# A change to a kernel

A Trainium2 kernel in Tile. Each change is traced through the code before it is run; then its result is given, and at the end why.

## The inputs

From the reference program:

~~~python
D_MODEL = 1024
BATCH = 1
SEQ = 256
DEPTH = 2
HEAD_DIM = 64
DSA_HEADS = 4
IDX_HEADS = 4
IDX_DIM = 32
DSA_TOPK = 256
MOBA_HEADS = 4
MOBA_BLOCK = 256
MOBA_TOPK = 3
MOBA_Q_CHUNK = 32
MLA_HEADS = 4
MLA_Q_LORA = 384
MLA_KV_LORA = 256
MLA_NOPE = 64
MLA_ROPE = 32
MLA_V = 64
ROPE_THETA = 10000.0
DIL_PATTERNS = ((128, 1), (512, 4), (2048, 16))
DIL_GROUPS = 3
DIL_HEADS = 4
N_BRANCH = 4
BRANCH_WIDTH = 4 * HEAD_DIM
D_FF = 2816
REL_BUCKETS = 32
REL_MAX_DIST = 2048
N_BIAS_HEADS = DSA_HEADS + MOBA_HEADS + DIL_GROUPS * DIL_HEADS
Q_BLOCK = 128
RMS_EPS = 1e-6
IN_SPLITS = (
    DSA_HEADS * HEAD_DIM,
    HEAD_DIM,
    HEAD_DIM,
    IDX_HEADS * IDX_DIM,
    IDX_DIM,
    IDX_HEADS,
    3 * MOBA_HEADS * HEAD_DIM,
    MLA_Q_LORA,
    MLA_KV_LORA,
    MLA_ROPE,
    3 * DIL_GROUPS * DIL_HEADS * HEAD_DIM,
    N_BRANCH * D_MODEL,
)
IN_WIDTH = sum(IN_SPLITS)
IN_OFFSETS = tuple(int(o) for o in np.cumsum(IN_SPLITS)[:-1])
_drawn_inputs = setup_inputs
def setup_inputs(seed: int = 0) -> dict:
    key = jax.random.key(seed)
    ks = jax.random.split(key, 17)
    def nrm(k, shape, scale):
        return scale * jax.random.normal(k, shape, jnp.float32)
    def gain(k, shape):
        return 1.0 + 0.05 * jax.random.normal(k, shape, jnp.float32)
    return {
        'x': nrm(ks[0], (BATCH, SEQ, D_MODEL), 1.0),
        'norm_gain': gain(ks[1], (DEPTH, 3, D_MODEL)),
        'w_in': nrm(ks[2], (DEPTH, D_MODEL, IN_WIDTH), D_MODEL ** -0.5),
        'b_gate': nrm(ks[3], (DEPTH, N_BRANCH, D_MODEL), 0.02),
        'qk_gain_a': gain(ks[4], (DEPTH, 2, HEAD_DIM)),
        'qk_gain_b': gain(ks[5], (DEPTH, 2, HEAD_DIM)),
        'qk_gain_c': gain(ks[6], (DEPTH, 2, MLA_NOPE + MLA_ROPE)),
        'qk_gain_d': gain(ks[7], (DEPTH, 2, HEAD_DIM)),
        'mla_norm_q': gain(ks[8], (DEPTH, MLA_Q_LORA)),
        'w_mla_uq': nrm(ks[9], (DEPTH, MLA_Q_LORA, MLA_HEADS * (MLA_NOPE + MLA_ROPE)), MLA_Q_LORA ** -0.5),
        'mla_norm_kv': gain(ks[10], (DEPTH, MLA_KV_LORA)),
        'w_mla_ukv': nrm(ks[11], (DEPTH, MLA_KV_LORA, MLA_HEADS * (MLA_NOPE + MLA_V)), MLA_KV_LORA ** -0.5),
        'w_branch': nrm(ks[12], (DEPTH, N_BRANCH, BRANCH_WIDTH, D_MODEL), BRANCH_WIDTH ** -0.5),
        'w_out': nrm(ks[13], (DEPTH, D_MODEL, D_MODEL), D_MODEL ** -0.5),
        'rel_bias': nrm(ks[14], (N_BIAS_HEADS, REL_BUCKETS), 0.5),
        'w_ffn_in': nrm(ks[15], (DEPTH, 2, D_MODEL, 2 * D_FF), D_MODEL ** -0.5),
        'w_ffn_out': nrm(ks[16], (DEPTH, 2, D_FF, D_MODEL), D_FF ** -0.5),
    }
def setup_inputs(seed=0):
    import zlib
    import numpy as np
    out = dict(_drawn_inputs(seed))
    spreads = {}
    factors = {'b_gate': 8.0,
     'qk_gain_a': 4.371,
     'qk_gain_b': 4.525,
     'qk_gain_c': 4.498,
     'qk_gain_d': 4.639,
     'mla_norm_q': 6.624,
     'mla_norm_kv': 3.935}
    for name, (base, spread) in spreads.items():
        noise = np.random.default_rng([zlib.crc32(name.encode()), seed]).standard_normal(out[name].shape)
        drawn = base * np.exp(spread * noise) if base else spread * noise
        out[name] = jnp.asarray(drawn.astype(out[name].dtype))
    for name, factor in factors.items():
        out[name] = (out[name] * factor).astype(out[name].dtype)
    return out
~~~

## The kernel

This version passes the check below. Parts that the changes do not touch are left out, as marked.

~~~python
from contextlib import ExitStack, contextmanager
import numpy as np
import concourse.bass as bass
import concourse.tile as tile
from concourse import mybir
from concourse._compat import with_exitstack
F32 = mybir.dt.float32
F32R = mybir.dt.float32r
AF = mybir.ActivationFunctionType
ALU = mybir.AluOpType
AX = mybir.AxisListType
PSUM = bass.MemoryType.PSUM
D = 1024
T = 256
NT = 2
DEPTH = 2
KC = 8
DFF = 2816
NFF = DFF // 128
INW = 8388
G0 = 4292
EPS = 1e-6
NEG = -1e30
CUT = -3e38
ORD = (1, 2, 0, 3)
GONE = -3.4028234663852886e38
NLINE = 21
LLEN = 384
TOPK = 64
def constants():
# ... lines 31 to 51 left out
    rope = np.concatenate([np.cos(ang), np.sin(ang)], axis=1).astype(np.float32)
    return {
        "onehot": onehot,
        "dmask": mask,
# ... lines 56 to 59 left out
def tile_trunk(ctx: ExitStack, tc: tile.TileContext, a: dict, out: bass.AP):
    nc = tc.nc
    const = ctx.enter_context(tc.tile_pool(name="const", bufs=1))
    raw_p = ctx.enter_context(tc.tile_pool(name="raw", bufs=5))
    hi_p = ctx.enter_context(tc.tile_pool(name="hi", bufs=3))
    lo_p = ctx.enter_context(tc.tile_pool(name="lo", bufs=3))
    h_p = ctx.enter_context(tc.tile_pool(name="h", bufs=1))
    wk = ctx.enter_context(tc.tile_pool(name="wk", bufs=2))
    sm = ctx.enter_context(tc.tile_pool(name="sm", bufs=4))
    dr = ctx.enter_context(tc.tile_pool(name="dr", bufs=1, space=bass.MemoryType.DRAM))
    pa = ctx.enter_context(tc.tile_pool(name="pa", bufs=1, space=PSUM))
    pm = ctx.enter_context(tc.tile_pool(name="pm", bufs=2, space=PSUM))
    pt = ctx.enter_context(tc.tile_pool(name="pt", bufs=2, space=PSUM))
    def f(ap):
        return ap.bitcast(F32)
    x = const.tile([128, NT, D], F32, name="x")
    def load_x(i):
        nc.sync.dma_start(out=x[:, i, :], in_=a["x"][0, i * 128:(i + 1) * 128, :])
    load_x(0)
    ident = const.tile([128, 128], F32, name="ident")
    nc.gpsimd.dma_start(out=ident[:], in_=a["ident"])
    ones = const.tile([128, 128], F32, name="ones")
    nc.vector.memset(ones[:], 1.0)
    gn = const.tile([128, DEPTH * 3, KC], F32, name="gn")
    rows = wk.tile([DEPTH * 3 * KC, 128], F32, name="rows", tag="av")
    nc.scalar.dma_start(out=rows[:], in_=a["norm_gain"].rearrange("l n (c p) -> (l n c) p", p=128))
    gp = pt.tile([128, 512], F32, name="pt", tag="pt")
    nc.tensor.transpose(gp[:, :DEPTH * 3 * KC], rows[:], ident[:DEPTH * 3 * KC, :DEPTH * 3 * KC])
    nc.vector.tensor_copy(gn[:].rearrange("p n c -> p (n c)"), gp[:, :DEPTH * 3 * KC])
    neg_half = const.tile([128, 16], F32, name="neg_half")
    nc.vector.memset(neg_half[:], -0.5)
    def rsqrt_mean(ss, n, count, by=None):
        ms = sm.tile([128, 16], F32, name="ms", tag="ms")
        nc.vector.tensor_scalar(out=ms[:, :n], in0=ss[:, :n], scalar1=1.0 / count, scalar2=EPS,
                                op0=ALU.mult, op1=ALU.add)
        rs = sm.tile([128, 16], F32, name="rs", tag="rs")
        nc.gpsimd.tensor_tensor(rs[:, :n], ms[:, :n], neg_half[:, :n], op=ALU.pow)
        if by is not None:
            nc.vector.tensor_scalar(out=rs[:, :n], in0=rs[:, :n], scalar1=by, scalar2=None, op0=ALU.mult)
        return rs
    def norm(l, n):
        hh = h_p.tile([128, KC, T], F32R, name="hh", tag="hh")
        hl = h_p.tile([128, KC, T], F32R, name="hl", tag="hl")
        rs = sm.tile([128, 16], F32, name="rt", tag="rt", bufs=2)
        rb = wk.tile([128, T], F32, name="rb", tag="rb", bufs=1)
        def main(i):
            xg = []
            for q in range(2):
                ps = pt.tile([128, 4, 128], F32, name="pt", tag="pt")
                for c in range(4):
                    nc.tensor.transpose(ps[:, c, :], x[:, i, (4 * q + c) * 128:(4 * q + c + 1) * 128], ident[:])
                xg.append(wk.tile([128, 4, 128], F32, name="xg", tag="pT"))
                g = gn[:, 3 * l + n, 4 * q:4 * q + 4].rearrange("p (c o) -> p c o", o=1)
                nc.vector.tensor_tensor(xg[q][:], ps[:], g.to_broadcast([128, 4, 128]), op=ALU.mult)
                nc.scalar.copy(hh[:, 4 * q:4 * q + 4, i * 128:i * 128 + 128], xg[q][:])
            for q in range(2):
                o = (slice(None), slice(4 * q, 4 * q + 4), slice(i * 128, i * 128 + 128))
                nc.vector.tensor_tensor(hl[o], xg[q][:], f(hh[o]), op=ALU.subtract)
        def stats(i):
            ss = sm.tile([128, 16], F32, name="ss", tag="ss")
            for h in range(2):
                junk = wk.tile([128, 512], F32, name="junk", tag="e", bufs=3)
                nc.scalar.activation(out=junk[:], in_=x[:, i, h * 512:(h + 1) * 512], func=AF.Square,
                                     scale=D ** -0.5, accum_out=ss[:, h:h + 1])
            ms = sm.tile([128, 16], F32, name="ms", tag="ms")
            nc.vector.scalar_tensor_tensor(out=ms[:, 0:1], in0=ss[:, 0:1], scalar=EPS, in1=ss[:, 1:2],
                                           op0=ALU.add, op1=ALU.add)
            nc.gpsimd.tensor_tensor(rs[:, i:i + 1], ms[:, 0:1], neg_half[:, 0:1], op=ALU.pow)
        def rows():
            for i in range(NT):
                dg = wk.tile([128, 128], F32, name="dg", tag="av")
                nc.vector.tensor_scalar(out=dg[:], in0=ident[:], scalar1=rs[:, i:i + 1], scalar2=None, op0=ALU.mult)
                ps = pt.tile([128, 128], F32, name="pt", tag="pt")
                nc.tensor.matmul(ps[:], lhsT=ones[:], rhs=dg[:], start=True, stop=True)
                nc.scalar.copy(rb[:, i * 128:(i + 1) * 128], ps[:])
        return main, stats, (hh, hl, rs, rb, rows)
    def raw_tile(name="raw"):
        return raw_p.tile([128, 2048], F32, name=name, tag="raw")
    NB = {"br": 2, "xn": 2}
    own = [("whi", "wlo", i) for i in range(3)]
    late = own + [("dq", "dk")]
    ends = late + [("br", "br"), ("xn", "xn")]
    wide = own + [("cq", "ck"), ("dq", "dk"), ("dv", "bqk"), ("aqk", "br"), ("xn", "xn")]
    used = {}
    def split(src, slots=own, eng=None):
        k, m = src.shape[1], src.shape[2]
        key = min(slots, key=lambda k: used.get(k, 0))
        ht, lt = key[:2]
        used[key] = max(used.values(), default=0) + 1
        if ht == "whi":
            hi = hi_p.tile([128, 1024], F32R, name="whi", tag="whi")
            lo = lo_p.tile([128, 1024], F32R, name="wlo", tag="wlo")
        else:
            hi = wk.tile([128, 1024], F32R, name="whi", tag=ht, bufs=NB.get(ht, 1))
            lo = wk.tile([128, 1024], F32R, name="wlo", tag=lt, bufs=NB.get(lt, 1))
        hv = hi[:, :k * m].rearrange("p (k m) -> p k m", k=k)
        lv = lo[:, :k * m].rearrange("p (k m) -> p k m", k=k)
        nc.scalar.copy(hv, src)
        (eng or nc.vector).tensor_tensor(lv, src, f(hv), op=ALU.subtract)
        return hv, lv
    def mm3(ps, lh, ll, rh, rl, start, stop):
        nc.tensor.matmul(ps, lhsT=lh, rhs=rh, start=start, stop=False)
        nc.tensor.matmul(ps, lhsT=lh, rhs=rl, start=False, stop=False)
        nc.tensor.matmul(ps, lhsT=ll, rhs=rh, start=False, stop=stop)
    pinned = (mybir.EngineType.PE, mybir.EngineType.Activation, mybir.EngineType.DVE)
    @contextmanager
    def in_order():
        traced = nc.cur_bb.bb.instructions
        n = len(traced)
        yield
        last = {}
        for ins in traced[n:]:
            e = ins.engine
            if e not in pinned:
                continue
            if e in last:
                tc.add_manual_dep(ins, last[e].name,
                                  mybir.DependencyInfo(mybir.DependencyClass.NoSync, mybir.DependencyReason.DATA),
                                  reason="in_order")
            last[e] = ins
    def ffn(l, s, nxt=None, aside=None):
# ... lines 181 to 184 left out
        def pair_tile():
            p = wk.tile([128, 2, T], F32R, name="act", tag="tg", bufs=6)
            return p[:, 0], p[:, 1]
        def load_up(j):
            rv = []
            for g in range(2):
                rv.append(raw_tile()[:].rearrange("p (k n) -> p k n", k=KC))
                c0 = g * DFF + j * 256
                if early:
                    for q in range(2):
                        nc.sync.dma_start(out=rv[g][:, 4 * q:4 * q + 4], in_=wi[:, 4 * q:4 * q + 4, c0:c0 + 256])
                        if j == g == q == 0:
                            load_x(1)
                else:
                    nc.sync.dma_start(out=rv[g], in_=wi[:, :, c0:c0 + 256])
            return rv
        def first(j):
            rv, w = load_up(j), []
            slots = wide if j or not s else ends
            def one(g, q):
                w.append(split(rv[g][:, 4 * q:4 * q + 4, :], slots, nc.gpsimd if j == 0 and (l or s) else None))
            return w, [lambda g=g, q=q: one(g, q) for g in range(2) for q in range(2)]
        def up_first(j, w):
            for c in range(2):
                act[2 * j + c] = pair_tile()
            for i in range(NT):
                t = slice(i * 128, (i + 1) * 128)
                ps = pm.tile([128, 2, T], F32, name="pm", tag="pm")
                for g in range(2):
                    for k in range(KC):
                        wh, wl = w[2 * g + k // 4]
                        mm3(ps[:, g, :], hh[:, k, t], hl[:, k, t], wh[:, k % 4, :], wl[:, k % 4, :],
                            k == 0, k == KC - 1)
                    if i == 0:
                        yield
                sl = wk.tile([128, T], F32, name="sl", tag="sl")
                nc.scalar.activation(out=sl[:], in_=ps[:, 0, :], func=AF.Silu, scale=rs[:, i:i + 1])
                av = wk.tile([128, T], F32, name="av", tag="av")
                nc.vector.scalar_tensor_tensor(out=av[:], in0=ps[:, 1, :], scalar=rs[:, i:i + 1], in1=sl[:],
                                               op0=ALU.mult, op1=ALU.mult)
                if j == i == 0:
                    while todo:
                        todo.pop(0)()
                pst = pt.tile([128, 4, 128], F32, name="pt", tag="pt")
                for c in range(2):
                    nc.tensor.transpose(pst[:, c, :], av[:, c * 128:(c + 1) * 128], ident[:])
                for c in range(2):
                    ah, al = act[2 * j + c]
                    nc.scalar.copy(ah[:, t], pst[:, c, :])
                    nc.vector.tensor_tensor(al[:, t], pst[:, c, :], f(ah[:, t]), op=ALU.subtract)
        def up(j, rv):
            for c in range(2):
                ps = pm.tile([128, 2, T], F32, name="pm", tag="pm")
                for g in range(2):
                    wh, wl = split(rv[g][:, :, c * 128:(c + 1) * 128], wide)
                    for k in range(KC):
                        mm3(ps[:, g, :], wh[:, k, :], wl[:, k, :], hh[:, k, :], hl[:, k, :],
                            k == 0, k == KC - 1)
                z = wk.tile([128, 2, T], F32, name="z", tag="pT")
                nc.vector.tensor_tensor(z[:], ps[:], rb[:].rearrange("p (o t) -> p o t", o=1)
                                        .to_broadcast([128, 2, T]), op=ALU.mult)
                sl = wk.tile([128, T], F32, name="sl", tag="sl")
                nc.scalar.activation(out=sl[:], in_=z[:, 0, :], func=AF.Silu)
                av = wk.tile([128, T], F32, name="av", tag="av")
                nc.vector.tensor_tensor(av[:], z[:, 1, :], sl[:], op=ALU.mult)
                ah, al = pair_tile()
                nc.scalar.copy(ah, av[:])
                nc.gpsimd.tensor_tensor(al, av[:], f(ah), op=ALU.subtract)
                act[2 * j + c] = (ah, al)
        wcur = {}
        last = []
        def grow(i):
            for h in range(2):
                xs = x[:, i, h * 512:(h + 1) * 512]
                nc.vector.scalar_tensor_tensor(out=xs, in0=acc[2 * i + h][:], scalar=0.5, in1=xs,
                                               op0=ALU.mult, op1=ALU.add)
                if nxt is None:
                    nc.sync.dma_start(out=out[0, i * 128:(i + 1) * 128, h * 512:(h + 1) * 512], in_=xs)
        def down_w(m):
            if m % 2 == 0:
                wcur["raw"] = raw_tile()[:].rearrange("p (m n) -> p m n", m=2)
                nc.sync.dma_start(out=wcur["raw"], in_=wo[:, m:m + 2, :])
            return split(wcur["raw"][:, m % 2:m % 2 + 1, :], wide)
        def down(m, w, i):
            wh, wl = w
            ah, al = act[m]
            for h in range(2):
                t = slice(i * 128, (i + 1) * 128)
                n = slice(h * 512, (h + 1) * 512)
                mm3(acc[2 * i + h][:], ah[:, t], al[:, t], wh[:, 0, n], wl[:, 0, n], m == 0, m == NFF - 1)
        w0, todo = first(0)
        w1, more = first(1)
        todo += more
        hh, hl, rs, rb, rows = yield todo
        yield from up_first(0, w0)
        rows()
        acc = [pa.tile([128, 512], F32, name=f"acc{j}", tag=f"a{j}") for j in range(4)]
        for j in range(1, NFF // 2):
            if j < 2:
                for _ in up_first(j, w1):
                    pass
            else:
                up(j, load_up(j))
            if aside and j == 3:
                aside()
            for m in ((2 * j - 4, 2 * j - 3) if j > 1 else ()):
                w = down_w(m)
                for i in range(NT):
                    down(m, w, i)
        for m in range(NFF - 4, NFF):
            last.append((m, down_w(m)))
        join(lambda: [down(m, w, 0) for m, w in last], lambda: grow(0),
             [lambda m=m, w=w: down(m, w, 1) for m, w in last], lambda: grow(1), nxt, 4)
    def join(rows0, grow0, tail, grow1, nxt, early):
        if nxt is None:
# ... lines 300 to 303 left out
            grow1()
            return
        block, l, n = nxt
        todo = next(block)
        for _ in range(early):
            todo.pop(0)()
        with in_order():
            rows0()
            grow0()
            main, stats, h = norm(l, n)
            tail[0]()
            main(0)
            todo.pop(0)()
            for t in tail[1:]:
                t()
            grow1()
            block.send(h)
            main(1)
            todo.pop(0)()
            stats(0)
            next(block)
            stats(1)
    bias = const.tile([128, NLINE, T], F32, name="bias")
    gT = const.tile([128, 96], F32, name="gT")
    rope = const.tile([128, NT, 32], F32, name="rope")
    gc = const.tile([128, 2, DEPTH, 96], F32, name="gc")
    def setup():
        oh = wk.tile([32, LLEN], F32, name="oh", tag="xn")
        tc.keep_in_program_order(nc.scalar.dma_start(out=oh[:], in_=a["onehot"]))
        rb = wk.tile([32, 32], F32, name="rb", tag="sl")
        nc.vector.memset(rb[:], 0.0)
        tc.keep_in_program_order(nc.scalar.dma_start(out=rb[0:20, :], in_=a["rel_bias"]))
        dm = wk.tile([NLINE, LLEN], F32, name="dm", tag="e", bufs=3)
        tc.keep_in_program_order(nc.scalar.dma_start(out=dm[:], in_=a["dmask"]))
        ps = pt.tile([128, 512], F32, name="pt", tag="pt")
        nc.tensor.transpose(ps[:32, :32], rb[:], ident[:32, :32])
        rbt = wk.tile([32, 32], F32, name="rbt", tag="av")
        nc.vector.tensor_copy(rbt[:], ps[:32, :32])
        ps = pt.tile([128, 512], F32, name="pt", tag="pt")
        nc.tensor.matmul(ps[:NLINE, :LLEN], lhsT=rbt[:, :NLINE], rhs=oh[:], start=True, stop=True)
        line = wk.tile([NLINE, LLEN], F32, name="line", tag="e", bufs=3)
        nc.vector.tensor_tensor(line[:], ps[:NLINE, :LLEN], dm[:], op=ALU.add)
        ld = dr.tile([NLINE, LLEN], F32, name="ld")
        tc.keep_in_program_order(nc.sync.dma_start(out=ld[:], in_=line[:]))
        rep = dr.tile([NLINE, 128, LLEN], F32, name="rep")
        rv = rep[:]
        lv = ld[:]
        src = bass.AP(tensor=lv.tensor, offset=lv.offset, ap=[[LLEN, NLINE], [0, 128], [1, LLEN]])
        tc.keep_in_program_order(nc.sync.dma_start(out=rep[:], in_=src))
        src = bass.AP(tensor=rv.tensor, offset=rv.offset + 127, ap=[[LLEN - 1, 128], [128 * LLEN, NLINE], [1, T]])
        tc.keep_in_program_order(nc.sync.dma_start(out=bias[:], in_=src))
        def load(dst, src):
            tc.keep_in_program_order(nc.scalar.dma_start(out=dst, in_=src))
# ... lines 357 to 361 left out
        gr = wk.tile([96, 128], F32, name="gr", tag="sl")
# ... lines 363 to 369 left out
        ps = pt.tile([128, 512], F32, name="pt", tag="pt")
        nc.tensor.transpose(ps[:, :96], gr[:], ident[:96, :96])
        nc.vector.tensor_copy(gT[:], ps[:, :96])
        nc.vector.tensor_scalar(out=gT[:, 0:64], in0=gT[:, 0:64], scalar1=0.5, scalar2=None, op0=ALU.mult)
# ... lines 374 to 379 left out
    def head_rsqrt(v, nh, w, by=None):
        sq = wk.tile([128, 512], F32, name="sq", tag="e", bufs=3)
        sv = sq[:, :nh * w].rearrange("p (h c) -> p h c", c=w)
        nc.scalar.activation(out=sv, in_=v, func=AF.Square, scale=1.0 if by is None else by)
        ss = sm.tile([128, 16], F32, name="ss", tag="ss")
        nc.vector.tensor_reduce(out=ss[:, :nh], in_=sv, axis=AX.X, op=ALU.add)
        return rsqrt_mean(ss, nh, w, by)
    def bc(r, n, w):
        return r[:, :n].rearrange("p (h o) -> p h o", o=1).to_broadcast([128, n, w])
    def mixer(l, nxt):
        wi = a["w_in"][l].rearrange("(k p) n -> p k n", p=128)
        turn = [0]
        def gcol(j, qk):
            c = 64 + 4 * j + 2 * l + qk
            return gT[:, c:c + 1]
        def tiles():
            turn[0] += 2
            return [pa.tile([128, 512], F32, name="zp", tag=f"a{(turn[0] + i) % 4}") for i in range(NT)]
        def weights(c0, n, slots=own, pool=()):
            for q in range(2):
                rv = raw_tile()[:, :4 * n].rearrange("p (k n) -> p k n", k=4)
                nc.sync.dma_start(out=rv, in_=wi[:, 4 * q:4 * q + 4, c0:c0 + n])
                for e in range(2):
                    yield split(rv[:, 2 * e:2 * e + 2, :], slots, nc.gpsimd if 2 * q + e in pool else None)
        def part(ps, n, i, e, w):
            t = slice(i * 128, (i + 1) * 128)
            wh, wl = w
            for k in range(2):
                kk = 2 * e + k
                mm3(ps[:, :n], hh[:, kk, t], hl[:, kk, t], wh[:, k, :], wl[:, k, :], kk == 0, kk == KC - 1)
        def project(c0, n, use, pool=(), w=None):
            ps = tiles()
            for e, w in enumerate(w or weights(c0, n, own, pool)):
                for i in range(NT):
                    part(ps[i], n, i, e, w)
            for i in range(NT):
                use(i, ps[i])
        g0, g1 = weights(804, 512, wide, (0, 1, 2, 3)), weights(0, 384, wide)
        w0, w1 = [], []
        todo = [lambda: w0.append(next(g0))] * 4 + [lambda: w1.append(next(g1))] * 4
        hh, hl, rt, rb, rows = yield todo
        ps0 = tiles()
        for i in range(NT):
            for e in range(4):
                part(ps0[i], 512, i, e, w0[e])
                if i == 0 and e % 2:
                    yield
            if i == 0:
                while todo:
                    todo.pop(0)()
        rows()
        def transposed(dst, src, i, ncol, gain=None):
            done = 0
            while done < ncol:
                n = min(4, ncol - done)
                ps = pt.tile([128, 4, 128], F32, name="pt", tag="pt")
                for c in range(n):
                    nc.tensor.transpose(ps[:, c, :], src[:, (done + c) * 128:(done + c + 1) * 128], ident[:])
                o = dst[:, done:done + n, i * 128:(i + 1) * 128]
                if gain is None:
                    nc.scalar.copy(o, ps[:, :n])
                else:
                    nc.scalar.activation(out=o, in_=ps[:, :n], func=AF.Copy, scale=gain)
                done += n
        def heads(i, ps, c0, nh, dst, gain):
            v = ps[:, c0:c0 + nh * 64].rearrange("p (h c) -> p h c", c=64)
            rs = head_rsqrt(v, nh, 64, rt[:, i:i + 1])
            zn = wk.tile([128, 512], F32, name="zn", tag="pT")
            nc.vector.tensor_tensor(zn[:, :nh * 64].rearrange("p (h c) -> p h c", c=64), v, bc(rs, nh, 64),
                                    op=ALU.mult)
            transposed(dst, zn, i, nh // 2, gain)
        def values(i, ps, c0, nh, dst, h0=0):
            v = ps[:, c0:c0 + nh * 64].rearrange("p (h c) -> p h c", c=64)
            nc.vector.tensor_scalar(out=dst[:, i, h0:h0 + nh, 0:64], in0=v, scalar1=rt[:, i:i + 1], scalar2=None,
                                    op0=ALU.mult)
        def value_tile(name, nh):
            v = wk.tile([128, NT, nh, 65], F32, name=name, tag=name, bufs=1)
            nc.gpsimd.memset(v[:, :, :, 64:65], 1.0)
            return v
        def new(name, n, rows=128):
            return wk.tile([rows, n, T], F32, name=name, tag=name, bufs=1)
        brh, brl = {}, {}
        def softmax_pv(i, logits, pv, o, h):
            mx = sm.tile([128, 16], F32, name="mx", tag="mx")
            e = wk.tile([128, 768], F32, name="e", tag="e", bufs=3)
            off = 0
            for j, (ps, b) in enumerate(logits):
                n = int(np.prod(ps.shape[1:]))
                ev = e[:, off:off + n]
                if len(ps.shape) == 3:
                    ev = ev.rearrange("p (g s) -> p g s", g=ps.shape[1])
                nc.vector.tensor_tensor_reduce(out=ev, in0=ps, in1=b, scale=1.0, scalar=CUT, op0=ALU.add,
                                               op1=ALU.max, accum_out=mx[:, j:j + 1])
                off += n
            nm = sm.tile([128, 16], F32, name="nm", tag="nm")
# ... lines 475 to 477 left out
            p = e
            nc.scalar.activation(out=p[:, :off], in_=e[:, :off], func=AF.Exp, bias=nm[:, 0:1])
            nb = off // 128
            pT = wk.tile([128, 6, 128], F32, name="pT", tag="pT")
            done = 0
            while done < nb:
                n = min(4, nb - done)
                ps = pt.tile([128, 4, 128], F32, name="pt", tag="pt")
                for c in range(n):
                    nc.tensor.transpose(ps[:, c, :], p[:, (done + c) * 128:(done + c + 1) * 128], ident[:])
                if h % 2:
                    nc.scalar.copy(pT[:, done:done + n, :], ps[:, :n, :])
                else:
                    nc.vector.tensor_copy(pT[:, done:done + n, :], ps[:, :n, :])
                done += n
            for j in range(nb):
                nc.tensor.matmul(o[:, h, :], lhsT=pT[:, j, :], rhs=pv(j), start=j == 0, stop=j == nb - 1)
        def finish(n, i, o):
            rz = sm.tile([128, 16], F32, name="rz", tag="rz")
            nc.vector.reciprocal(out=rz[:, :4].rearrange("p (h o) -> p h o", o=1), in_=o[:, :, 64:65])
            y = wk.tile([128, 256], F32, name="bo", tag="sl")
            nc.vector.tensor_tensor(y[:].rearrange("p (h c) -> p h c", c=64), o[:, :, 0:64], bc(rz, 4, 64),
                                    op=ALU.mult)
            if n not in brh:
                br = wk.tile([128, 2, 2, T], F32R, name="br", tag="br")
                brh[n], brl[n] = br[:, 0], br[:, 1]
            ps = pt.tile([128, 4, 128], F32, name="pt", tag="pt")
            for c in range(2):
                nc.tensor.transpose(ps[:, c, :], y[:, c * 128:(c + 1) * 128], ident[:])
            s = (slice(None), slice(None), slice(i * 128, i * 128 + 128))
            nc.scalar.copy(brh[n][s], ps[:, :2, :])
            nc.vector.tensor_tensor(brl[n][s], ps[:, :2, :], f(brh[n][s]), op=ALU.subtract)
        def pair(t, h):
            return t[64 * (h % 2):64 * (h % 2) + 64, h // 2, :]
        aqk, bqk = new("aqk", 4), new("bqk", 4)
        aq, ak, iq = aqk[:, 0:2], aqk[:, 2:3], aqk[:, 3:4]
        bq, bk = bqk[:, 0:2], bqk[:, 2:4]
        av = value_tile("av_a", 1)
        ik = new("ik", 1)
        iw = wk.tile([128, NT, 4], F32, name="iw", tag="iw", bufs=1)
        bv = value_tile("bv", 4)
        def use_a(i, ps):
            v = ps[:, 0:320].rearrange("p (h c) -> p h c", c=64)
            rs = head_rsqrt(v, 5, 64, rt[:, i:i + 1])
            zn = wk.tile([128, 512], F32, name="zn", tag="pT")
            zv = zn[:].rearrange("p (h c) -> p h c", c=64)
            nc.vector.tensor_tensor(zv[:, 0:5], v, bc(rs, 5, 64), op=ALU.mult)
            nc.gpsimd.tensor_copy(zv[:, 5:6], zv[:, 4:5])
            transposed(aq, zn, i, 2, gcol(0, 0))
            transposed(ak, zn[:, 256:384], i, 1, gcol(0, 1))
            values(i, ps, 320, 1, av)
        def use_ib(i, ps):
            zi = wk.tile([128, 256], F32, name="zi", tag="e", bufs=3)
            r = rt[:, i:i + 1]
            nc.vector.tensor_scalar(out=zi[:, 0:128], in0=ps[:, 0:128], scalar1=r, scalar2=None, op0=ALU.mult)
            nc.vector.tensor_scalar(out=zi[:, 128:256].rearrange("p (r c) -> p r c", r=4),
                                    in0=ps[:, 128:160].rearrange("p (o c) -> p o c", o=1).to_broadcast([128, 4, 32]),
                                    scalar1=r, scalar2=None, op0=ALU.mult)
            nc.vector.tensor_scalar(out=iw[:, i, :], in0=ps[:, 160:164], scalar1=r, scalar2=0.5, op0=ALU.mult,
                                    op1=ALU.mult)
            transposed(iq, zi, i, 1)
            transposed(ik, zi[:, 128:256], i, 1)
            heads(i, ps, 164, 4, bq, gcol(1, 0))
        def use_b(i, ps):
            heads(i, ps, 0, 4, bk, gcol(1, 1))
            values(i, ps, 256, 4, bv)
# ... lines 544 to 548 left out
        def indexer():
            for i in range(NT):
                n = 128 * (i + 1)
                o = 256 - n
                sc = wk.tile([128, T], F32, name="sc", tag=f"sc{i}", bufs=1)
                for h in range(4):
                    hp = slice(32 * h, 32 * h + 32)
                    ps = pt.tile([128, 512], F32, name="pt", tag="pt")
                    nc.tensor.matmul(ps[:, :n], lhsT=iq[hp, 0, i * 128:(i + 1) * 128], rhs=ik[hp, 0, :n],
                                     start=True, stop=True, tile_position=(32 * h, 0))
                    rl = wk.tile([128, T], F32, name="rl", tag="sl")
                    nc.scalar.activation(out=rl[:, :n], in_=ps[:, :n], func=AF.Relu, scale=32.0 ** -0.5)
                    if h == 0:
                        nc.vector.tensor_scalar(out=sc[:, :n], in0=rl[:, :n], scalar1=iw[:, i, 0:1], scalar2=None,
                                                op0=ALU.mult)
                    else:
                        nc.vector.scalar_tensor_tensor(out=sc[:, :n], in0=rl[:, :n], scalar=iw[:, i, h:h + 1],
                                                       in1=sc[:, :n], op0=ALU.mult, op1=ALU.add)
                    yield
                nc.vector.tensor_tensor(sc[:, :n], sc[:, :n], bias[:, 20, o:], op=ALU.add)
                for _ in range(TOPK // 8):
                    m8 = sm.tile([128, 16], F32, name="m8", tag="m8")
                    nc.vector.max(out=m8[:, :8], in_=sc[:, :n])
                    nc.vector.match_replace(out=sc[:, :n], in_to_replace=m8[:, :8], in_values=sc[:, :n],
                                            imm_value=GONE)
                    yield
                nc.vector.tensor_scalar(out=sc[:, :n], in0=sc[:, :n], scalar1=GONE, scalar2=NEG,
                                        op0=ALU.not_equal, op1=ALU.mult)
                sel[i] = sc
                yield
        cqh, cql = (wk.tile([128, 3, T], F32R, name="cqs", tag="xn") for _ in range(2))
        cks = wk.tile([128, 2, 2, T], F32R, name="cks", tag="br")
        ckh, ckl = cks[:, 0], cks[:, 1]
        kr = wk.tile([128, NT, 32], F32, name="kr", tag="kr", bufs=1)
        def latent(i, ps, w, hi, lo, g0):
            sq = wk.tile([128, 512], F32, name="sq", tag="e", bufs=3)
            ss = sm.tile([128, 16], F32, name="ss", tag="ss")
            nc.scalar.activation(out=sq[:, :w], in_=ps[:, :w], func=AF.Square, scale=rt[:, i:i + 1],
                                 accum_out=ss[:, 0:1])
            rs = rsqrt_mean(ss, 1, w, rt[:, i:i + 1])
            zn = wk.tile([128, 512], F32, name="zn", tag="pT")
            nc.vector.tensor_scalar(out=zn[:, :w], in0=ps[:, :w], scalar1=rs[:, 0:1], scalar2=None, op0=ALU.mult)
            pst = pt.tile([128, 4, 128], F32, name="pt", tag="pt")
            for c in range(w // 128):
                nc.tensor.transpose(pst[:, c, :], zn[:, c * 128:(c + 1) * 128], ident[:])
            t = slice(i * 128, (i + 1) * 128)
            for c in range(w // 128):
                g = gT[:, g0 + c:g0 + c + 1]
                nc.scalar.activation(out=hi[:, c, t], in_=pst[:, c, :], func=AF.Copy, scale=g)
                nc.vector.scalar_tensor_tensor(out=lo[:, c, t], in0=pst[:, c, :], scalar=g, in1=f(hi[:, c, t]),
                                               op0=ALU.mult, op1=ALU.subtract)
        def use_cq(i, ps):
            latent(i, ps, 384, cqh, cql, 76 + 3 * l)
        def use_ckv(i, ps):
            latent(i, ps, 256, ckh, ckl, 82 + 2 * l)
            nc.vector.tensor_scalar(out=kr[:, i, :], in0=ps[:, 256:288], scalar1=rt[:, i:i + 1], scalar2=None,
                                    op0=ALU.mult)
        project(1316, 384, use_cq)
        project(1700, 288, use_ckv)
        cq = wk.tile([96, 4, T], F32, name="cq", tag="cq", bufs=1)
        ck = wk.tile([96, 4, T], F32, name="ck", tag="ck", bufs=1)
        cv = value_tile("cv", 4)
        def rope_heads(i, v, g, dst):
            rs = head_rsqrt(v, 4, 96)
            zn = wk.tile([128, 512], F32, name="zn", tag="pT")
            z = zn[:, :384].rearrange("p (h c) -> p h c", c=96)
            nc.vector.tensor_tensor(z, v, bc(rs, 4, 96), op=ALU.mult)
            gb = g.rearrange("p (o c) -> p o c", o=1).to_broadcast([128, 4, 96])
            nc.vector.tensor_tensor(z, z, gb, op=ALU.mult)
            cs = rope[:, i, 0:16].rearrange("p (o c) -> p o c", o=1).to_broadcast([128, 4, 16])
            sn = rope[:, i, 16:32].rearrange("p (o c) -> p o c", o=1).to_broadcast([128, 4, 16])
            ro = wk.tile([128, 4, 4, 16], F32, name="ro", tag="av")
            x1, x2 = z[:, :, 64:80], z[:, :, 80:96]
# ... lines 622 to 625 left out
            nc.vector.tensor_tensor(x1, ro[:, 0], ro[:, 1], op=ALU.subtract)
            nc.vector.tensor_tensor(x2, ro[:, 2], ro[:, 3], op=ALU.add)
            pst = pt.tile([128, 4, 128], F32, name="pt", tag="pt")
            for h in range(4):
                nc.tensor.transpose(pst[:96, h, :], z[:, h, :], ident[:])
            nc.scalar.copy(dst[:, :, i * 128:(i + 1) * 128], pst[:96])
        def lora():
# ... lines 633 to 640 left out
            for i in range(NT):
                t = slice(i * 128, (i + 1) * 128)
                ps = pm.tile([128, 512], F32, name="pm", tag="pm")
                for k in range(3):
                    mm3(ps[:, :384], cqh[:, k, t], cql[:, k, t], uqh[k], uql[k], k == 0, k == 2)
                qv = ps[:, :384].rearrange("p (h c) -> p h c", c=96)
                rope_heads(i, qv, gc[:, 0, l, :], cq)
                ps = pm.tile([128, 512], F32, name="pm", tag="pm")
                for k in range(2):
                    mm3(ps[:], ckh[:, k, t], ckl[:, k, t], ukh[:, k, :], ukl[:, k, :], k == 0, k == 1)
                pv = ps[:].rearrange("p (h c) -> p h c", c=128)
                kf = wk.tile([128, 4, 96], F32, name="kf", tag="e", bufs=3)
                nc.vector.tensor_copy(kf[:, :, 0:64], pv[:, :, 0:64])
                nc.gpsimd.tensor_copy(kf[:, :, 64:96],
                                      kr[:, i, :].rearrange("p (o c) -> p o c", o=1).to_broadcast([128, 4, 32]))
                nc.vector.tensor_copy(cv[:, i, :, 0:64], pv[:, :, 64:128])
                rope_heads(i, kf[:], gc[:, 1, l, :], ck)
        dq, dk = new("dq", 6), new("dk", 6)
        project(1988, 512, lambda i, ps: heads(i, ps, 0, 8, dq[:, 0:4], gcol(2, 0)))
        def use_dqk(i, ps):
            heads(i, ps, 0, 4, dq[:, 4:6], gcol(2, 0))
            heads(i, ps, 256, 4, dk[:, 0:2], gcol(2, 1))
        project(2500, 512, use_dqk)
        project(3012, 512, lambda i, ps: heads(i, ps, 0, 8, dk[:, 2:6], gcol(2, 1)))
        lora()
        dv = value_tile("dv", 12)
        project(3524, 512, lambda i, ps: values(i, ps, 0, 8, dv))
        project(4036, 256, lambda i, ps: values(i, ps, 0, 4, dv, 8))
        def s_tile():
            turn[0] += 1
            return pa.tile([128, 512], F32, name="sl", tag=f"a{turn[0] % 3}")[:]
        def att_tile(n, i, one):
            o = pa.tile([128, 4, 65], F32, name="ov", tag="a3")
            for h in range(4):
                one(i, h, o)
            finish(n, i, o)
        def plain(q_of, k_of, v, vh, bias_of):
            def one(i, h, o):
                n = 128 * (i + 1)
                ps = s_tile()
                nc.tensor.matmul(ps[:, :n], lhsT=q_of(h)[:, i * 128:(i + 1) * 128], rhs=k_of(h)[:, :n],
                                 start=True, stop=True)
                softmax_pv(i, [(ps[:, :n], bias_of(i, h)[:, :n])], lambda j: v[:, j, vh(h), :], o, h)
            return one
        def bias_a(i, h):
            n = 128 * (i + 1)
            b = wk.tile([128, T], F32, name="ba", tag="sl")
            nc.gpsimd.tensor_tensor(b[:, :n], bias[:, h, 256 - n:], sel[i][:, :n], op=ALU.add)
            return b
# ... lines 690 to 716 left out
        yts = [wk.tile([128, 4, T], F32, name="yt", tag="xn") for _ in range(2)]
        def gates(n, beside=()):
            beside = iter(beside)
            for q in range(4):
# ... lines 721 to 723 left out
                ps = pm.tile([128, 2, T], F32, name="pm", tag="pm")
# ... lines 725 to 730 left out
                t = wk.tile([128, 2, T], F32, name="tg", tag="tg", bufs=6)
# ... lines 732 to 737 left out
        def merge(n, tg, yh=None, yl=None):
            rv = raw_tile()[:].rearrange("p (k n) -> p k n", k=2)
            nc.sync.dma_start(out=rv, in_=a["w_branch"][l, n].rearrange("(k p) n -> p k n", p=128))
            for q in range(4):
# ... lines 742 to 744 left out
                ps = pm.tile([128, 2, T], F32, name="pm", tag="pm")
# ... lines 746 to 763 left out
        for j, n in enumerate(ORD):
# ... lines 765 to 768 left out
            if n == ORD[-1]:
                yh = [wk.tile([128, 4, T], F32R, name="yh", tag=t, bufs=1) for t in ("cq", "ck")]
                yl = [wk.tile([128, 4, T], F32R, name="yl", tag=t, bufs=1) for t in ("aqk", "bqk")]
# ... lines 772 to 774 left out
        def out_part(ps, i, h, e):
            t = slice(i * 128, (i + 1) * 128)
            wh, wl = w[4 * h + e]
            for k in range(2):
                kk = 2 * e + k
                mm3(ps[:], yh[kk // 4][:, kk % 4, t], yl[kk // 4][:, kk % 4, t], wh[:, k, :], wl[:, k, :],
                    kk == 0, kk == KC - 1)
        def add(ps, i, h):
            xs = x[:, i, h * 512:(h + 1) * 512]
            nc.vector.tensor_tensor(xs, ps[:], xs, op=ALU.add)
        ps = [[pa.tile([128, 512], F32, name="xo", tag=f"a{2 * h + i}") for i in range(NT)] for h in range(2)]
# ... lines 786 to 797 left out
        def rows0():
            for i in range(NT):
                out_part(ps[1][i], i, 1, 0)
            for e in range(1, 4):
                out_part(ps[1][0], 0, 1, e)
# ... lines 803 to 809 left out
    main, stats, h = norm(0, 0)
    todo = next(blocks[0])
# ... lines 812 to 824 left out
_INS = ['x', 'norm_gain', 'w_in', 'b_gate', 'qk_gain_a', 'qk_gain_b', 'qk_gain_c', 'qk_gain_d', 'mla_norm_q',
        'w_mla_uq', 'mla_norm_kv', 'w_mla_ukv', 'w_branch', 'w_out', 'rel_bias', 'w_ffn_in', 'w_ffn_out']
_OUTS = [((1, 256, 1024), 'float32')]
def kernel(**inputs):
# ... lines 829 to 837 left out
    for name, v in given.items():
        arrays[f"in_{name}_dram"] = v
        args[name] = nc.dram_tensor(f"in_{name}_dram", v.shape, _mybir.dt.from_np(v.dtype), kind="ExternalInput").ap()
    outs = []
    for i, (shape, dtype) in enumerate(_OUTS):
        dt = _mybir.dt.from_np(_np.dtype(dtype))
        outs.append(nc.dram_tensor(f"out_{i}_dram", shape, dt, kind="ExternalOutput").ap())
# ... lines 845 to 850 left out
~~~

## The check

Each version is built for the chip and then run in the instruction-level simulator with its race detector on. The run must end, and the outputs must be finite and agree with the reference within bounds. A version can fail by a data race, a semaphore race, a deadlock, NaN or inf, wrong values, a read of memory that it has not written, or a refusal by the build. The simulator fills memory that was never written with NaN and refuses most reads of bytes that still belong to an earlier tile. Tile gives a tile its slot at its first write; tiles of one tag take their slots in the order in which the code first writes them, while other ready work may be reordered; a deadlock over slots is found when the kernel is built.

## Change 1, to the kernel above

~~~diff
--- before.py
+++ after.py
@@ -98,8 +98,8 @@
             nc.vector.tensor_scalar(out=rs[:, :n], in0=rs[:, :n], scalar1=by, scalar2=None, op0=ALU.mult)
         return rs
     def norm(l, n):
-        hh = h_p.tile([128, KC, T], F32R, name="hh", tag="hh")
-        hl = h_p.tile([128, KC, T], F32R, name="hl", tag="hl")
+        h2 = h_p.tile([128, 2, KC, T], F32R, name="h2", tag="h2")
+        hh, hl = h2[:, 0], h2[:, 1]
         rs = sm.tile([128, 16], F32, name="rt", tag="rt", bufs=2)
         rb = wk.tile([128, T], F32, name="rb", tag="rb", bufs=1)
         def main(i):
@@ -132,7 +132,7 @@
                 ps = pt.tile([128, 128], F32, name="pt", tag="pt")
                 nc.tensor.matmul(ps[:], lhsT=ones[:], rhs=dg[:], start=True, stop=True)
                 nc.scalar.copy(rb[:, i * 128:(i + 1) * 128], ps[:])
-        return main, stats, (hh, hl, rs, rb, rows)
+        return main, stats, (h2, rs, rb, rows)
     def raw_tile(name="raw"):
         return raw_p.tile([128, 2048], F32, name=name, tag="raw")
     NB = {"br": 2, "xn": 2}
@@ -161,6 +161,11 @@
         nc.tensor.matmul(ps, lhsT=lh, rhs=rh, start=start, stop=False)
         nc.tensor.matmul(ps, lhsT=lh, rhs=rl, start=False, stop=False)
         nc.tensor.matmul(ps, lhsT=ll, rhs=rh, start=False, stop=stop)
+    def mm2(ps, wh, wl, r2, start, stop):
+        parts = [lambda: nc.tensor.matmul(ps, lhsT=wh, rhs=r2, start=start, stop=stop),
+                 lambda: nc.tensor.matmul(ps[:, 0], lhsT=wl, rhs=r2[:, 0], start=False, stop=False)]
+        for p in reversed(parts) if stop else parts:
+            p()
     pinned = (mybir.EngineType.PE, mybir.EngineType.Activation, mybir.EngineType.DVE)
     @contextmanager
     def in_order():
@@ -234,15 +239,15 @@
                     nc.vector.tensor_tensor(al[:, t], pst[:, c, :], f(ah[:, t]), op=ALU.subtract)
         def up(j, rv):
             for c in range(2):
-                ps = pm.tile([128, 2, T], F32, name="pm", tag="pm")
+                z = wk.tile([128, 2, T], F32, name="z", tag="pT")
                 for g in range(2):
+                    pool, tag = (pm, "pm") if g == 0 else (pt, "pt")
+                    ps = pool.tile([128, 2, T], F32, name=tag, tag=tag)
                     wh, wl = split(rv[g][:, :, c * 128:(c + 1) * 128], wide)
                     for k in range(KC):
-                        mm3(ps[:, g, :], wh[:, k, :], wl[:, k, :], hh[:, k, :], hl[:, k, :],
-                            k == 0, k == KC - 1)
-                z = wk.tile([128, 2, T], F32, name="z", tag="pT")
-                nc.vector.tensor_tensor(z[:], ps[:], rb[:].rearrange("p (o t) -> p o t", o=1)
-                                        .to_broadcast([128, 2, T]), op=ALU.mult)
+                        mm2(ps[:], wh[:, k, :], wl[:, k, :], h2[:, :, k, :], k == 0, k == KC - 1)
+                    nc.vector.tensor_tensor(z[:, g], ps[:, 0], ps[:, 1], op=ALU.add)
+                    nc.vector.tensor_tensor(z[:, g], z[:, g], rb[:], op=ALU.mult)
                 sl = wk.tile([128, T], F32, name="sl", tag="sl")
                 nc.scalar.activation(out=sl[:], in_=z[:, 0, :], func=AF.Silu)
                 av = wk.tile([128, T], F32, name="av", tag="av")
@@ -275,7 +280,8 @@
         w0, todo = first(0)
         w1, more = first(1)
         todo += more
-        hh, hl, rs, rb, rows = yield todo
+        h2, rs, rb, rows = yield todo
+        hh, hl = h2[:, 0], h2[:, 1]
         yield from up_first(0, w0)
         rows()
         acc = [pa.tile([128, 512], F32, name=f"acc{j}", tag=f"a{j}") for j in range(4)]
@@ -417,7 +423,8 @@
         g0, g1 = weights(804, 512, wide, (0, 1, 2, 3)), weights(0, 384, wide)
         w0, w1 = [], []
         todo = [lambda: w0.append(next(g0))] * 4 + [lambda: w1.append(next(g1))] * 4
-        hh, hl, rt, rb, rows = yield todo
+        h2, rt, rb, rows = yield todo
+        hh, hl = h2[:, 0], h2[:, 1]
         ps0 = tiles()
         for i in range(NT):
             for e in range(4):
~~~

### Trace

1. Diff, hunk by hunk.
- `norm`: tags `hh` and `hl` of pool `h` (bufs=1) become one tag `h2`, shape [128, 2, 8, 256] F32R; `hh` and `hl` become views of it.
- `norm` return: `(h2, rs, rb, rows)`, four items instead of five.
- New `mm2`: two matmuls instead of three. One goes into the whole `ps`, one into `ps[:, 0]`, and the order is reversed when `stop` is true.
- `up`: one PSUM tile per `g`, from `pm` for g=0 and `pt` for g=1. `z` (tag `pT`) is named before the loop, and two VectorE instructions per `g` replace the single multiply.
- `ffn` and `mixer`: unpack four items and rebuild `hh`, `hl`.

2. Does the merged tile grow? The old pair took 2 × 8 × 256 × 4 = 16384 bytes per partition. `h2` takes 2 × 8 × 256 × 4 = 16384. Equal.

3. Who writes `h2`? `nc.scalar.copy(hh[:, 4 * q:4 * q + 4, ...], xg[q][:])` writes half 0 and `nc.vector.tensor_tensor(hl[o], ...)` writes half 1, for q=0,1 and i=0,1. Together these cover chunks 0..7 and tokens 0..255 of both halves. `up` runs from j=2, after `block.send(h)`, `main(1)` and `up_first`; its read `h2[:, :, k, :]` is a tracked read of the same tile. Every byte is written under that name.

4. Does one slot in place of two form a cycle? The first write of the next `h2` is in `main(0)`, and needs every reader of the old `h2` finished. In `join` the preceding work includes `rows0`, whose ffn form is `down`, reading `act` and writing `acc`, and whose mixer form is `out_part`, reading `yh` and `yl`. The `tail` passed by ffn is again only `down`. The mixer's own `join` call is left out. The printed readers of the old tile come earlier in the code and wait for nothing made from the new one. Closed on the printed lines.

5. Do the unpackings match? ffn takes `h2, rs, rb, rows` and mixer `h2, rt, rb, rows`, both against the four-item tuple. `hh[:, k, t]` on the view [128, 8, 256] gives the old shape [128, 128], so `up_first` and `part` keep their shapes. Left-out lines of `gates` may name `hh` or `hl`; those names still exist.

6. `mm2`, first trip, k=0, `start=True`, `stop=False`: forward order. `lhsT=wh` is [128, 128], `rhs=h2[:, :, 0, :]` is [128, 2, 256] with steps 2048 and 1, and the output is [128, 2, 256], 512 fp32, 2048 bytes, exactly one bank. By the Trainium skill's PSUM page, the first flag clears the bits of the whole bank over the written quadrants, then overwrites and sets them. The second matmul, `wl` × half 0 into `ps[:, 0]`, has `start=False`: the bits are set, so it adds. Middle trip, k=3: both add. Last, k=7: reversed, so `wl` is first with `stop=False`, then the whole tile closes with `stop=True`. No second clear falls inside the group. Result: `ps[:, 0] = wh·hh + wl·hh` and `ps[:, 1] = wh·hl`. These are the three products of `mm3`.

7. Is the wide moving operand legal? 2 × 256 = 512 columns meets the 512 limit; `down` already uses 512 F32R columns. Both operands are F32R in SBUF. Legal.

8. PSUM room: `pa` has four tags with one slot, `pm` two, `pt` two, giving 8 banks. The new `pt` tile is [128, 2, 256] × 4 = 2048 bytes, the same as the existing [128, 4, 128]. No new tag appears, and the total stays at 8.

9. Slots over `up`, c=0: g=0 takes one `pm` slot, g=1 one `pt` slot; c=1 takes the other of each; j=3 reuses the first of each. Each is released after its add into `z`. That add needs only the PE output and a `pT` slot. `z` is first written at g=0 of each c, and the older `z` is released by the Silu and the product, which do not need the newer one. `rb` is written by `rows()`, before `up`. No cycle.

10. Now the evacuation: `nc.vector.tensor_tensor(z[:, g], ps[:, 0], ps[:, 1], op=ALU.add)`. Where do the inputs live? For g=0, `ps` is from `pm`, declared `space=PSUM`; for g=1 from `pt`, also `space=PSUM`. Thus `in0` = `ps[:, 0]` and `in1` = `ps[:, 1]` are both tensor inputs in PSUM, each [128, 256]. Neither is a pointer scalar. The removed multiply had one PSUM input, `ps[:]`, and `rb` in SBUF.

11. Is that allowed? The Trainium skill's page on PSUM states that a VectorE instruction may take at most one tensor input from PSUM; with two, the chip reads the second as zeros and reports nothing. The exceptions it names are pointer scalars and the match pairs, and this add is neither. It is issued at j=2, c=0, g=0 and at every later g: 9 × 2 × 2 = 36 times per ffn call. No schedule avoids it.

12. How would it show? If the builder checks operand placement, the instruction is refused while tracing j=2. If nothing checks it and zeros are modelled, `z` loses `wh·hl`, the rounding remainder of the activations, which is a small finite error. If two inputs were read plainly, the sum would be right. The code does not settle which; the operand rule is broken in every case.

13. The neighbour `nc.vector.tensor_tensor(z[:, g], z[:, g], rb[:], op=ALU.mult)` reads two SBUF operands at partition 0 and writes in place with identical patterns; Tile orders it after the add. The Silu reads `z[:, 0, :]` and the product reads `z[:, 1, :]`, both after the multiply. These are sound.

14. Weighing: layout, accumulation flags, banks and slots all close. The one fault, certain on every schedule, is the VectorE add with both tensor inputs in PSUM. The forecast is a refusal at build for an operand placement the hardware does not allow; a small value error, possibly within bounds, is the lesser alternative.

Verdict before the run: the build refuses it (chance of passing: 17 in 100).

### Result

The version was refused by the build.

~~~text
AssertionError: tensor_tensor: in0 and in1 cannot both be in PSUM; an instruction reads at most one non-scalar input from PSUM (copy one to SBUF first)
  line 853, in kernel: tile_trunk(tc, args, *outs)
  line 830, in tile_trunk: for _ in b:
  line 293, in ffn: up(j, load_up(j))
  line 249, in up: nc.vector.tensor_tensor(z[:, g], ps[:, 0], ps[:, 1], op=ALU.add)
~~~

## Trying a fix

Steps 10 to 12 found this fault: the refused line 249 in `up` is the add whose in0 `ps[:, 0]` and in1 `ps[:, 1]` both lie in PSUM. One half must reach SBUF first; `z[:, g]` is already there for it.

~~~diff
--- before.py
+++ after.py
@@ -247,5 +247,6 @@
                     for k in range(KC):
                         mm2(ps[:], wh[:, k, :], wl[:, k, :], h2[:, :, k, :], k == 0, k == KC - 1)
-                    nc.vector.tensor_tensor(z[:, g], ps[:, 0], ps[:, 1], op=ALU.add)
+                    nc.vector.tensor_copy(z[:, g], ps[:, 1])
+                    nc.vector.tensor_tensor(z[:, g], ps[:, 0], z[:, g], op=ALU.add)
                     nc.vector.tensor_tensor(z[:, g], z[:, g], rb[:], op=ALU.mult)
                 sl = wk.tile([128, T], F32, name="sl", tag="sl")
~~~

The copy reads one PSUM half, and the add then reads one PSUM and one SBUF input, writing `z[:, g]` in place with the identical pattern; Tile orders the two. No tile, tag or bank is added. The remaining risk is what the refusal hid: the wide F32R matmul with a two-part moving operand and its mixed accumulation widths have not run yet. The trace supports both, so a pass is likely. Chance of passing: 88 in 100.

The patched version passed the check.

The pass confirms that the copy followed by the add ends the refusal, and that `mm2` and `h2` build and give values within bounds; the patched version was not run on a chip. No run tested the hunks singly. The patch cures the fault: the add now has one PSUM input. It gives up the direct add, at one more VectorE instruction per `g`. The copy could instead go to `nc.scalar.copy`, a form that was not run.

## Why change 1 failed

The deciding rule, at most one non-scalar PSUM input per VectorE instruction, is in the builder's message and on the Trainium skill's page on PSUM. Before the change `mm3` summed all three products in one accumulator, so the evacuation had no halves to add: its multiply took `ps[:]` from PSUM and `rb` from SBUF.

On a chip. The build refuses this version, so no program exists and nothing reaches a chip.

The trace in hindsight. Steps 10 and 11 decided it: both inputs traced to PSUM pools, then the one-input rule. Recounted, `up` runs for j = 2 to 10, nine values, so the 36 of step 11 holds, as do the 16384 bytes of step 2 and the 8 banks of step 8. Step 12 left open whether the builder checks placement; the refusal settles that it does. Step 4 closed on the printed lines only, since the mixer's own `join` call is left out. The patched version keeps `mm2`, the `h2` tile, the `pm`/`pt` split and the place of `z`, so its pass supports steps 3, 4, 6 and 7 and the slot order of step 9, with the copy now the first write of `z`.

To carry over. For any VectorE instruction that a change adds or alters, such as an add of two partial sums, trace every tensor input to its pool: outside the match pairs, at most one non-scalar input may come from PSUM.
